# A change to a kernel

A Trainium2 kernel in raw Bass. Each change is traced through the code before it is run; then its result is given, and at the end why.

## The inputs

From the reference program:

~~~python
D_MODEL = 1024
BATCH = 1
SEQ = 256
DEPTH = 2
CHUNK = 64
N_A_LAYERS = max(1, DEPTH // 2)
N_B_LAYERS = DEPTH - N_A_LAYERS
N_HEADS = 16
HEAD_DIM = D_MODEL // N_HEADS
Q_BLOCK = 128
CONV_K = 31
N_EXPERTS = 16
N_GROUPS = 4
EXPERTS_PER_GROUP = N_EXPERTS // N_GROUPS
TOP_K = 2
D_EXPERT = D_MODEL
MOE_BLOCK = 256
ALPHA = (2.0 * DEPTH) ** 0.25
BETA = (8.0 * DEPTH) ** -0.25
LN_EPS = 1e-5
kernel_name = "yoco_conformer_fox_grouped_moe_deepnorm"
_drawn_inputs = setup_inputs
def setup_inputs(seed: int = 0) -> dict:
    key = jax.random.key(seed)
    ks = jax.random.split(key, 32)
    D, H, F, E = D_MODEL, N_HEADS, D_EXPERT, N_EXPERTS
    f32 = jnp.float32
    def nrm(i, shape, scale):
        return jax.random.normal(ks[i], shape, f32) * scale
    w_kvf = jnp.concatenate([
        nrm(20, (D, D), D ** -0.5),
        nrm(21, (D, D), BETA * D ** -0.5),
        nrm(22, (D, H), 0.1 * D ** -0.5)], axis=1)
    return {
        "x": nrm(0, (BATCH, SEQ, D), 1.0),
        "c": nrm(1, (BATCH, D), 1.0),
        "w_ada": nrm(2, (DEPTH, D, 6 * D), 0.1 * D ** -0.5),
        "b_ada": nrm(3, (DEPTH, 6 * D), 0.01),
        "ln_mix_g": 1.0 + nrm(4, (DEPTH, D), 0.02),
        "ln_mix_b": nrm(5, (DEPTH, D), 0.02),
        "ln_ffn_g": 1.0 + nrm(6, (DEPTH, D), 0.02),
        "ln_ffn_b": nrm(7, (DEPTH, D), 0.02),
        "w_pw1": nrm(8, (N_A_LAYERS, D, 2 * D), D ** -0.5),
        "b_pw1": nrm(9, (N_A_LAYERS, 2 * D), 0.01),
        "w_dw": nrm(10, (N_A_LAYERS, CONV_K, 1, D), CONV_K ** -0.5),
        "b_dw": nrm(11, (N_A_LAYERS, D), 0.01),
        "conv_ln_g": 1.0 + nrm(12, (N_A_LAYERS, D), 0.02),
        "conv_ln_b": nrm(13, (N_A_LAYERS, D), 0.02),
        "w_pw2": nrm(14, (N_A_LAYERS, D, D), BETA * D ** -0.5),
        "b_pw2": nrm(15, (N_A_LAYERS, D), 0.01),
        "w_ada_kv": nrm(16, (D, 2 * D), 0.1 * D ** -0.5),
        "b_ada_kv": nrm(17, (2 * D,), 0.01),
        "w_kvf": w_kvf,
        "b_f": 1.0 + 4.0 * jax.random.uniform(ks[23], (H,), f32),
        "w_q": nrm(24, (N_B_LAYERS, D, D), D ** -0.5),
        "w_o": nrm(25, (N_B_LAYERS, D, D), BETA * D ** -0.5),
        "router_w": nrm(26, (D, E), D ** -0.5),
        "router_b": nrm(27, (E,), 0.01),
        "w_gate": nrm(28, (DEPTH, E, D, F), D ** -0.5),
        "w_up": nrm(29, (DEPTH, E, D, F), D ** -0.5),
        "w_down": nrm(30, (DEPTH, E, F, D), BETA * F ** -0.5),
    }
def setup_inputs(seed=0):
    import zlib
    import numpy as np
    out = dict(_drawn_inputs(seed))
    spreads = {}
    factors = {'b_pw1': 3.617, 'conv_ln_g': 3.615, 'b_ada_kv': 4.046}
    for name, (base, spread) in spreads.items():
        noise = np.random.default_rng([zlib.crc32(name.encode()), seed]).standard_normal(out[name].shape)
        drawn = base * np.exp(spread * noise) if base else spread * noise
        out[name] = __import__('jax').numpy.asarray(drawn.astype(out[name].dtype))
    for name, factor in factors.items():
        out[name] = (out[name] * factor).astype(out[name].dtype)
    return out
~~~

## The kernel

This version passes the check below. Parts that the changes do not touch are left out, as marked.

~~~python
# ... lines 1 to 3 stand in the diff
from concourse import mybir
F32 = mybir.dt.float32
I32 = mybir.dt.int32
ALU = mybir.AluOpType
ACT = mybir.ActivationFunctionType
AX = mybir.AxisListType
P = 128
BANK = 512
SLOTS = 32
STRIPS = 4
RING = 8
MASKED = -1e30
LN_EPS = 1e-5
def trunk_kernel(nc, x, c, w_ada, b_ada, ln_mix_g, ln_mix_b, ln_ffn_g, ln_ffn_b,
# ... lines 18 to 20 left out
    DEPTH, E, D, F = w_gate.shape
    SEQ = x.shape[1]
# ... lines 23 to 26 left out
    TT = SEQ // P
    KD = D // P
    KH = KD // 2
# ... lines 30 to 33 left out
    QUART = D // STRIPS
# ... lines 35 to 39 left out
    ADA_G = 4
# ... lines 41 to 47 left out
    L_MOE0 = L_ADA1_G0 + ADA_G
    L_ADA1_G1 = L_MOE0 + 6 * E
    L_WK = L_ADA1_G1 + ADA_G
    L_WV = L_WK + 2
    L_WQ = L_WV + 2
# ... lines 53 to 61 stand in the diff
        return w.rearrange("(h p k) f -> h p k f", h=2, p=P)
    wide_ada = [[w_ada[l, :, g * 2048:(g + 1) * 2048].rearrange("(p j k) f -> j p k f", j=ADA_G, k=2)
# ... lines 64 to 68 left out
    wk_h = long_halves(w_kvf[:, 0:D])
    wv_h = long_halves(w_kvf[:, D:2 * D])
    wq_h = long_halves(w_q[0])
# ... lines 72 to 89 stand in the diff
        colv = sb("colv", [P, KD, NROWS])
        cact = sb("cact", [P, KD])
# ... lines 92 to 96 left out
        ident = sb("ident", [P, P])
        before = sb("before", [P, P])
# ... lines 99 to 119 left out
        r_pos = sb("r_pos", [P, TT, E + 1])
        r_wn = sb("r_wn", [P, TT, E + 1])
        r_s = sb("r_s", [P, TT])
        r_over = sb("r_over", [1, E, SEQ // SLOTS])
        r_n = sb("r_n", [1, E])
        blocks_i = sb("blocks_i", [1, E], I32)
        at = [0]
        def part(n, **kw):
            a = work[:, at[0]:at[0] + n]
# ... lines 129 to 141 stand in the diff
        colrows = part(D)
        brow = part(D)
        SG = part(2 * SEQ, to="p (b t) -> p b t", b=2)
        crstd = part(SEQ)
        taps4 = CV[:, KD - 1, :].rearrange("p (g k m) -> p g k m", g=4, k=KD)
        at[0] = 0
        KT = part(KD * SEQ, to="p (k t) -> p k t", k=KD)
# ... lines 149 to 151 left out
        fe = part(SEQ)
        fl = part(SEQ)
        nfc = part(SEQ)
        hflat = hs[:, :, :].rearrange("p t d -> p (t d)")
        PR = hflat[:, 0:1152].rearrange("p (b n) -> p b n", b=3)
        PRT = hflat[:, 1152:1920].rearrange("p (b n) -> p b n", b=2)
        at[0] = 3 * KD * SEQ
# ... lines 159 to 166 stand in the diff
        c_in = sem("c_in")
# ... lines 168 to 189 left out
        spread_used = sem("spread_used")
        h_ready = sem("h_ready")
# ... lines 192 to 204 left out
        y_ready = sem("y_ready")
        y_read = sem("y_read")
        ln_var = sem("ln_var")
        ln_sd = sem("ln_sd")
        logits_done = sem("logits_done")
# ... lines 210 to 216 left out
        X_summed = sem("X_summed")
# ... lines 218 to 224 stand in the diff
        hhT_copied = sem("hhT_copied")
        GW_turned = sem("GW_turned")
        GWT_copied = sem("GWT_copied")
        down_done = sem("down_done")
        yb_copied = sem("yb_copied")
        k_done = sem("k_done")
        k_copied = sem("k_copied")
        v_done = sem("v_done")
# ... lines 233 to 263 left out
        def stacks(i):
            tile = hs[:, :, :].rearrange("p t d -> p (t d)")
            return tile[:, (i % 2) * D:(i % 2 + 1) * D].rearrange("p (g m c) -> p g m c", g=4, c=32)
# ... lines 267 to 271 left out
        SPREADS0 = 10
# ... lines 273 to 287 stand in the diff
            def load_pair(index, w):
# ... lines 289 to 301 stand in the diff
            load_wide(L_ADA0_G1, wide_ada[0][1])
# ... lines 303 to 306 left out
            load_experts(L_MOE0, 0)
# ... lines 308 to 315 left out
        def _(pool):
# ... lines 317 to 319 left out
            pool.memset(ident[:, :], 0.0).then_inc(consts, 1)
# ... lines 321 to 371 left out
        def _(act):
            def load_bias(tile, w, n, signal):
                for q in range(4):
                    src = w.rearrange("(g q n) -> q g n", g=n, q=4)[q:q + 1]
                    act.dma_start(tile[32 * q:32 * q + 1, :, :], src).then_inc(signal, 16)
            for t in range(TT):
                act.dma_start(xs[:, t, :], x[0, t * P:(t + 1) * P, :]).then_inc(x_in, 16)
            act.wait_ge(mods_zeroed, 3)
            load_bias(modv[0], b_ada[0], 3, mod0_in)
            for r, w in ((0, w_dw[0, :, 0, :]), (ROW_BA, b_pw1.rearrange("o (r d) -> (o r) d", r=2)), (ROW_BDW, b_dw),
                         (ROW_LNG, conv_ln_g), (ROW_LNB, conv_ln_b)):
                act.dma_start(colrows[r:r + w.shape[0], :], w).then_inc(colrows_in, 16)
            act.wait_ge(c_in, 16)
            act.activation(cact[:, :], cact[:, :], ACT.Silu).then_inc(c_acted, 1)
# ... lines 386 to 391 left out
            def copy_hT():
                for b in (0, 2):
                    act.wait_ge(h_turned, 4 * turned[0] + b + 1)
                    act.activation(hT[:, 2 * b:2 * b + 2, :], PS[:, b, :].rearrange("p (k t) -> p k t", k=2),
                                   ACT.Copy).then_inc(hT_copied, 1)
                turned[0] += 1
            norms = [0]
# ... lines 399 to 406 stand in the diff
                    norms[0] += 1
            def moe(l):
                act.wait_ge(lmax_ready, l + 1)
                act.activation(r_ex[:, :, :], r_ex[:, :, :], ACT.Exp).then_inc(lexp_ready, 1)
# ... lines 411 to 442 stand in the diff
            for f in range(KD):
# ... lines 444 to 448 left out
            def take_shifted(n):
# ... lines 450 to 452 left out
                act.activation(shifted(n), PS[:, 1 + n % 3, 0:SHIFTED], ACT.Copy).then_inc(shift_copied, 1)
# ... lines 454 to 497 left out
            def take_o(h):
                act.wait_ge(o_done, h + 1)
                r = HD * (h % 2)
                act.activation(hT[r:r + HD, h // 2, :], PS[r:r + HD, h % 2, 0:SEQ], ACT.Copy).then_inc(o_copied, 1)
# ... lines 502 to 510 left out
            for t in range(TT):
                act.wait_ge(x_done, t + 1)
                act.dma_start(out[0, t * P:(t + 1) * P, :], xs[:, t, :]).then_inc(out_done, 16)
            act.wait_ge(out_done, 16 * TT)
# ... lines 515 to 527 stand in the diff
                    ins.then_inc(half_free, owed[0])
                    owed[0] = 0
            def ada_load(index, j, bank):
                arrived(index + j)
                for kk in range(2):
                    k = 2 * j + kk
# ... lines 534 to 539 left out
                if j < ADA_G - 1:
                    last.then_inc(half_free, 1)
# ... lines 542 to 547 left out
            spreads = [0]
            def spread_row(row, col=None):
                n = spreads[0]
                if n >= 2:
                    pe.wait_ge(spread_used, n - 1)
# ... lines 553 to 558 left out
                spreads[0] += 1
            def spread_mod(tile, v):
                def row(i):
                    q = 2 * (v % 2) + i
                    return 32 * q, tile[32 * q:32 * q + 1, v // 2, :]
                spread_row(row)
# ... lines 565 to 573 stand in the diff
                for b in range(4):
# ... lines 575 to 581 stand in the diff
            def project(index, banks, done=None, chunk_ready=None):
                for h in range(2):
                    arrived(index + h)
                    for kk in range(KH):
                        k = KH * h + kk
                        if chunk_ready is not None:
# ... lines 588 to 595 left out
                    if h == 0 or done is None:
                        last.then_inc(half_free, 1)
# ... lines 598 to 600 left out
            def project_T(index, banks, done):
                for h in range(2):
                    arrived(index + h)
                    for kk in range(KH):
                        k = KH * h + kk
                        for f in range(KD):
                            last = pe.matmul(PS[:, banks + f // 2, (f % 2) * SEQ:(f % 2 + 1) * SEQ],
                                             quarter(index + h, kk, KH)[:, f * P:(f + 1) * P], hT[:, k, :],
                                             start=(k == 0 and f % 2 == 0), stop=(k == KD - 1),
                                             skip_group_check=True)
# ... lines 611 to 624 left out
            def moe(index, l):
# ... lines 626 to 629 left out
                last.then_inc(logits_done, 1)
# ... lines 631 to 648 left out
                        ada_load(L_ADA1_G0, j, B_Y)
# ... lines 650 to 664 stand in the diff
                    for cc in range(2):
# ... lines 666 to 767 stand in the diff
                last.then_inc(y_ready, 1)
            n_pe = ctx.enter_context(pe.register("blocks_pe"))
            pe.reg_mov(n_pe, 0)
            pe.wait_ge(consts, CONSTS)
            pe.wait_ge(c_spread, 1)
# ... lines 773 to 780 left out
            for q in range(4):
                for s in range(4):
                    of_shift = colv[:, :, s:TAPS:4]
                    last = pe.matmul(PS[32 * s:32 * s + 32, 1, 64 * q:64 * (q + 1)].rearrange("p (k m) -> p k m", k=KD)[:, :, 0:of_shift.shape[2]],
                                     ident[:, 32 * q:32 * q + 32], of_shift, start=True, stop=True,
                                     tile_position=(0, 32 * s), skip_group_check=True)
# ... lines 787 to 810 left out
            def shift_u(i):
                f = CONV_PE[i]
                pe.wait_ge(u_ready, f + 1)
                for q in range(4):
# ... lines 815 to 817 left out
                    for s in range(4):
                        last = pe.matmul(PS[32 * s:32 * s + 32, 1 + n % 3, 0:SHIFTED], ident[:, 32 * q:32 * q + 32],
                                         U[:, f, s:s + SHIFTED], start=True, stop=True, tile_position=(0, 32 * s),
                                         skip_group_check=True)
                    last.then_inc(u_shifted, 1)
            def conv_fours(i):
# ... lines 824 to 826 left out
                for m in range(FOURS):
                    for q in range(4):
                        last = pe.matmul(PS[32 * q:32 * q + 32, f, 0:SEQ], stacks(i)[:, q, m, :],
                                         shifted(4 * i + q)[:, 4 * m:4 * m + SEQ], start=(m == 0), stop=(m == FOURS - 1),
                                         tile_position=(0, 32 * q), skip_group_check=True)
# ... lines 832 to 952 left out
        def _(dve):
# ... lines 954 to 958 left out
            turned, adas, spreads, norms, ys = [0], [0], [0], [0], [0]
# ... lines 960 to 965 left out
            def add_ada(tile, g, bank):
                adas[0] += 1
                dve.wait_ge(ada_done, adas[0])
                dve.scalar_tensor_tensor(out=tile[:, g, :], in0=tile[:, g, :], scalar=plus1[:, g:g + 1],
                                         in1=PS[:, bank, :], op0=ALU.add, op1=ALU.add).then_inc(ada_added, 1)
            def spread_banks():
                n = spreads[0]
                dve.wait_ge(spread, n + 1)
                spreads[0] += 1
                b = 4 + 2 * (n % 2)
                return PS[:, b:b + 2, :].rearrange("p b n -> p (b n)")
            def with_row(dst, src, op, done=None):
                row = spread_banks()
                for t in range(TT):
                    last = dve.tensor_tensor(dst[:, t, :], src[:, t, :], row, op)
                    if done is not None:
                        last.then_inc(done, 1)
                if done is not None:
                    return
# ... lines 985 to 994 stand in the diff
            hn = [0]
            def close_sublayer(ada_next=None, done=None):
                ys[0] += 1
                row = spread_banks()
                for t in range(TT):
                    dve.wait_ge(y_read, 2 * (ys[0] - 1) + t + 1)
                    last = dve.tensor_tensor(hs[:, t, :], hs[:, t, :], row, ALU.mult)
                last.then_inc(spread_used, 1)
                dve.wait_ge(spread_used, spreads[0])
# ... lines 1004 to 1029 left out
            def moe(l):
# ... lines 1031 to 1067 left out
                link(dve.tensor_reduce(r_n[:, :], r_over[:, :, :], AX.X, ALU.add))
                link(dve.tensor_scalar(blocks_i[:, :], r_n[:, :], 1.0, None, ALU.max))
                dve.sem_inc(routed, 1)
                if l == 0:
                    add_ada(modv[1], 0, B_Y)
                def slots_of(end_slot):
# ... lines 1074 to 1121 stand in the diff
            link(dve.memset(U[:, :, PAD + SEQ:PAD + SEQ + 1], 0.0))
            dve.wait_ge(consts, CONSTS)
            dve.wait_ge(c_acted, 1)
            dve.tensor_copy(crep[:, :, :], cact[:, :].unsqueeze(2).to_broadcast([P, KD, 32])).then_inc(c_spread, 1)
# ... lines 1126 to 1139 left out
            for step, f, *taps in DVE_STEPS:
# ... lines 1141 to 1146 left out
                first, count = taps
                first = (first,) if isinstance(first, int) else first
                for i in range(count):
                    for fc, j0 in zip(f, first):
                        j = j0 + i
                        if j == 0:
                            dve.wait_ge(u_ready, fc + 1)
                            ins = dve.tensor_scalar(CV[:, fc, :], U[:, fc, 0:SEQ], colv[:, fc, 0:1],
                                                    colv[:, fc, ROW_BDW:ROW_BDW + 1], ALU.mult, ALU.add)
                        else:
                            dve.wait_ge(dchain, tap_done[fc])
                            ins = dve.scalar_tensor_tensor(out=CV[:, fc, :], in0=U[:, fc, j:j + SEQ],
# ... lines 1159 to 1238 left out
def kernel(**inputs):
# ... lines 1240 to 1245 left out
    for name in _INS:
        a = _np.ascontiguousarray(inputs[name])
        arrays[f"in_{name}_dram"] = a
        args.append(nc.dram_tensor(f"in_{name}_dram", a.shape, _mybir.dt.from_np(a.dtype), kind="ExternalInput").ap())
    shape = arrays["in_x_dram"].shape
    args.append(nc.dram_tensor("out_0_dram", shape, _mybir.dt.float32, kind="ExternalOutput").ap())
# ... lines 1252 to 1254 left out
~~~

## The check

Each version is built for the chip and then run in the instruction-level simulator with its race detector on. The run must end, and the outputs must be finite and agree with the reference within bounds. A version can fail by a data race, a semaphore race, a deadlock, NaN or inf, wrong values, a read of memory that it has not written, or a refusal by the build. The simulator fills memory that was never written with NaN and refuses most reads of bytes that still belong to an earlier tile.

## Change 1, to the kernel above

~~~diff
--- before.py
+++ after.py
@@ -1,3 +1,4 @@
+import collections
 import math
 from contextlib import ExitStack
 import concourse.bass as bass
@@ -53,9 +54,25 @@
     L_ADA1_G2 = L_WQ + 2
     L_WO = L_ADA1_G2 + ADA_G
     L_MOE1 = L_WO + 2
-    UNROLL = 4
-    TURN = 6 * UNROLL
-    assert TURN % RING == 0 and E % UNROLL == 0
+    LOADS = L_MOE1 + 6 * E
+    EXTRA = 0
+    home, earlier, visit, opens = [], [], [], {}
+    waiting, last_in, visits = collections.deque(range(RING)), {}, collections.Counter()
+    for i in range(LOADS):
+        l = next((l for l, first in enumerate((L_MOE0, L_MOE1)) if first <= i < first + 6 * E), None)
+        if l is not None and i == (L_MOE0, L_MOE1)[l] + RING:
+            for s in range(RING, RING + EXTRA):
+                waiting.appendleft(s)
+                opens[i + s - RING] = l
+        if l is None:
+            waiting = collections.deque(s for s in waiting if s < RING)
+        s = waiting.popleft()
+        waiting.append(s)
+        home.append(s)
+        earlier.append(None if i in opens else last_in.get(s))
+        last_in[s] = i
+        visits[s] += 1
+        visit.append(visits[s])
     def halves(w):
         return w.rearrange("(h k p) f -> h p k f", h=2, p=P)
     def long_halves(w):
@@ -72,18 +89,20 @@
     wo_h = halves(w_o[0])
     gate_h = w_gate.rearrange("l e (h p k) f -> (l e) h p k f", h=2, p=P)
     up_h = w_up.rearrange("l e (h p k) f -> (l e) h p k f", h=2, p=P)
-    down_h = w_down.rearrange("l e (h p k) f -> (l e) h p k f", h=2, p=P)
+    down_h = w_down.rearrange("l e (h q p c) f -> (l e) h p q c f", h=2, q=2, c=2)
     ctx = ExitStack()
     with ctx:
         def sb(name, shape, dt=F32):
             return ctx.enter_context(nc.sbuf_tensor(name, shape, dt))
         def sem(name):
             return ctx.enter_context(nc.semaphore(name))
+        def slot(index):
+            return ring[:, home[index], :] if home[index] < RING else spare
         ring = sb("ring", [P, RING, KH * D])
         xs = sb("xs", [P, TT, D])
         hs = sb("hs", [P, TT, D])
-        hT = sb("hT", [P, KD, SEQ])
-        work = sb("work", [P, 7168])
+        work = sb("work", [P, 7168 + KD * SEQ])
+        hT = work[:, 7168:7168 + KD * SEQ].rearrange("p (k t) -> p k t", k=KD)
         modv = [sb(f"modv{l}", [P, 3, BANK]) for l in range(DEPTH)]
         modkv = sb("modkv", [P, 1, BANK])
         lnrows = sb("lnrows", [P, D])
@@ -129,13 +148,15 @@
             at[0] += n
             return a.rearrange(kw["to"], **{k: v for k, v in kw.items() if k != "to"}) if kw else a
         Xg = part(QUART)
-        XT = part(QUART, to="p (c s) -> p c s", c=2)
-        hh = part(BANK)
-        hhT = part(KH * 2 * SLOTS, to="p (c s) -> p c s", c=KH)
-        yb = part(BANK)
+        XT = [part(QUART, to="p (c s) -> p c s", c=2) for _ in range(2)]
+        hh = [part(QUART) for _ in range(2)]
+        hhT = [part(QUART, to="p (c s) -> p c s", c=2) for _ in range(2)]
+        yb = [part(QUART) for _ in range(2)]
         G = part(TT * SLOTS, to="p (t s) -> p t s", t=TT)
         GW = part(TT * P, to="p (t r s) -> p t r s", t=TT, r=STRIPS)
-        GWT = part(SEQ)
+        GWT = [part(SEQ) for _ in range(2)]
+        assert at[0] <= 7168 + KD * SEQ - EXTRA * KH * D
+        spare = work[:, 7168 + KD * SEQ - KH * D:7168 + KD * SEQ]
         at[0] = 0
         U = part(KD * (SEQ + PAD + 1), to="p (k t) -> p k t", k=KD)
         CV = part(KD * SEQ, to="p (k t) -> p k t", k=KD)
@@ -159,8 +180,16 @@
         ltok, fq, rmax, nmax, rsum, rinv = (part(TT * HEADS, to="p (t h) -> p t h", t=TT) for _ in range(6))
         PS = ctx.enter_context(nc.psum_tensor("PS", [P, 8, BANK], F32))
         B_GATE, B_UP, B_Y, B_M = 4, 5, 6, 7
-        GU_BANK, X_BANK, GWT_BANK, HT_BANK, DOWN_BANK = 4, 5, 6, 7, 4
-        landed = [sem(f"landed{i}") for i in range(RING)]
+        X_BANK = 6
+        Kind = collections.namedtuple("Kind", "tile gate up hh gw down")
+        def left(bank):
+            return PS[:, bank, 0:QUART]
+        def right(bank):
+            return PS[:, bank, QUART:2 * QUART]
+        ALONE = Kind(1, left(4), left(5), left(7), left(7), left(5))
+        FIRST = Kind(0, left(4), right(4), left(7), left(5), left(7))
+        SECOND = Kind(1, left(5), right(5), left(4), left(7), left(5))
+        landed = [sem(f"landed{i}") for i in range(RING + EXTRA)]
         half_free = sem("half_free")
         consts = sem("consts")
         colrows_in = sem("colrows_in")
@@ -218,7 +247,8 @@
         X_copied = sem("X_copied")
         X_turned = sem("X_turned")
         XT_copied = sem("XT_copied")
-        gate_up_done = sem("gate_up_done")
+        gate_done = sem("gate_done")
+        up_done = sem("up_done")
         sil_ready = sem("sil_ready")
         hh_ready = sem("hh_ready")
         hh_turned = sem("hh_turned")
@@ -273,15 +303,17 @@
         block = ctx.enter_context(nc.Block())
         @block.sync
         def _(sp):
-            def load(index, source, turn=0):
-                if isinstance(turn, int):
-                    if index + 1 > RING:
-                        sp.wait_ge(half_free, index + 1 - RING)
+            def load(index, source):
+                if index in opens:
+                    sp.wait_ge(logits_done, opens[index] + 1)
+                elif earlier[index] is not None:
+                    sp.wait_ge(half_free, earlier[index] + 1)
+                where = slot(index)
+                if len(source.shape) == 3:
+                    where = where.rearrange("p (k f) -> p k f", k=source.shape[1])
                 else:
-                    sp.wait_ge(half_free, turn + (index + 1 - RING))
-                n = source.shape[-2]
-                sp.dma_start(ring[:, index % RING, :].rearrange("p (k f) -> p k f", k=n),
-                             source).then_inc(landed[index % RING], 16)
+                    where = where.rearrange("p (q c f) -> p q c f", q=2, c=2)
+                sp.dma_start(where, source).then_inc(landed[home[index]], 16)
             def load_wide(index, w):
                 for j in range(ADA_G):
                     load(index + j, w[j])
@@ -289,13 +321,10 @@
                 for h in range(2):
                     load(index + h, w[h])
             def load_experts(index, l):
-                with sp.Fori(0, E // UNROLL) as turn:
-                    for i in range(UNROLL):
-                        e = turn * UNROLL + (l * E + i)
-                        for m, (w, h) in enumerate(((gate_h, 0), (up_h, 0), (gate_h, 1), (up_h, 1),
-                                                    (down_h, 0), (down_h, 1))):
-                            load(index + 6 * i + m,
-                                 w[bass.ds(e, 1), h].rearrange("o p k f -> (o p) k f"), turn * TURN)
+                for e in range(E):
+                    for m, w in enumerate((gate_h, up_h, down_h)):
+                        for h in range(2):
+                            load(index + 6 * e + 2 * m + h, w[l * E + e, h])
             sp.dma_start(cact[:, :], c.rearrange("o (p k) -> (o p) k", p=P)).then_inc(c_in, 16)
             load_wide(L_ADA0_G0, wide_ada[0][0])
             load_wide(L_PW1, wide_pw1)
@@ -399,8 +428,11 @@
             def layer_norm_root():
                 act.wait_ge(y_ready, norms[0] // TT + 1)
                 for t in range(TT):
-                    act.activation(hs[:, t, :], PS[:, 2 * t:2 * t + 2, :].rearrange("p b n -> p (b n)"),
-                                   ACT.Copy).then_inc(y_read, 1)
+                    if norms[0] // TT % 2:
+                        y, dst = PS[:, 0:STRIPS, QUART * t:QUART * (t + 1)], hs[:, t, :].rearrange("p (b n) -> p b n", b=STRIPS)
+                    else:
+                        y, dst = PS[:, 2 * t:2 * t + 2, :].rearrange("p b n -> p (b n)"), hs[:, t, :]
+                    act.activation(dst, y, ACT.Copy).then_inc(y_read, 1)
                 for t in range(TT):
                     act.wait_ge(ln_var, norms[0] + 1)
                     act.activation(rstd[:, t:t + 1], mv[:, t, 1:2], ACT.Sqrt, bias=eps[:, 0:1]).then_inc(ln_sd, 1)
@@ -411,32 +443,44 @@
                 def take_x(n):
                     act.wait_ge(X_summed, n)
                     act.activation(Xg, PS[:, X_BANK, 0:QUART], ACT.Copy).then_inc(X_copied, 1)
-                def gate(n):
-                    act.wait_ge(gate_up_done, n)
-                    act.activation(hh[64:P, :], PS[0:64, GU_BANK, :], ACT.Silu).then_inc(sil_ready, 1)
-                def take_result(n):
+                def silu(n, kind):
+                    act.wait_ge(gate_done, n)
+                    act.activation(hh[kind.tile], kind.gate, ACT.Silu).then_inc(sil_ready, 1)
+                def take_hhT(n, kind):
                     act.wait_ge(hh_turned, n)
-                    act.activation(hhT.rearrange("p c s -> p (c s)"), PS[:, HT_BANK, 0:KH * 2 * SLOTS],
-                                   ACT.Copy).then_inc(hhT_copied, 1)
+                    act.activation(hhT[kind.tile].rearrange("p c s -> p (c s)"), kind.hh, ACT.Copy).then_inc(hhT_copied, 1)
+                def take_y(n, kind):
                     act.wait_ge(down_done, n)
-                    act.activation(yb, PS[:, DOWN_BANK, :], ACT.Copy).then_inc(yb_copied, 1)
+                    act.activation(yb[kind.tile], kind.down, ACT.Copy).then_inc(yb_copied, 1)
+                def alone(n, more):
+                    silu(n, ALONE)
+                    if more:
+                        take_x(n + 1)
+                    take_hhT(n, ALONE)
+                    take_y(n, ALONE)
+                    act.reg_add(n_act, n_act, 1)
+                def pair(n, more):
+                    take_x(n + 1)
+                    silu(n, FIRST)
+                    silu(n + 1, SECOND)
+                    if more:
+                        take_x(n + 2)
+                    take_hhT(n, FIRST)
+                    take_hhT(n + 1, SECOND)
+                    take_y(n, FIRST)
+                    take_y(n + 1, SECOND)
+                    act.reg_add(n_act, n_act, 2)
                 act.wait_ge(routed, l + 1)
                 take_x(act.snap(n_act) + 1)
-                with act.Fori(0, E) as e:
-                    blocks = act.value_load(blocks_i[0:1, bass.ds(e, 1)], min_val=1, max_val=SEQ // SLOTS)
+                for e in range(E):
+                    blocks = act.value_load(blocks_i[0:1, e:e + 1], min_val=1, max_val=SEQ // SLOTS)
+                    with act.If(blocks < 2):
+                        alone(act.snap(n_act) + 1, e < E - 1)
                     with act.If(blocks > 1):
-                        with act.Fori(0, blocks - 1):
-                            n = act.snap(n_act) + 1
-                            gate(n)
-                            take_x(n + 1)
-                            take_result(n)
-                            act.reg_add(n_act, n_act, 1)
-                    n = act.snap(n_act) + 1
-                    gate(n)
-                    with act.If(e < E - 1):
-                        take_x(n + 1)
-                    take_result(n)
-                    act.reg_add(n_act, n_act, 1)
+                        with act.If(blocks > 2):
+                            with act.Fori(0, blocks - 2):
+                                alone(act.snap(n_act) + 1, True)
+                        pair(act.snap(n_act) + 1, e < E - 1)
             n_act = ctx.enter_context(act.register("blocks_act"))
             act.reg_mov(n_act, 0)
             copy_hT()
@@ -515,13 +559,9 @@
         @block.tensor
         def _(pe):
             def quarter(index, k, n):
-                return ring[:, index % RING, :].rearrange("p (k f) -> p k f", k=n)[:, k, :]
-            def arrived(index, turn=None):
-                rounds = index // RING
-                if turn is None:
-                    pe.wait_ge(landed[index % RING], 16 * (rounds + 1))
-                else:
-                    pe.wait_ge(landed[index % RING], turn * (16 * TURN // RING) + 16 * (rounds + 1))
+                return slot(index).rearrange("p (k f) -> p k f", k=n)[:, k, :]
+            def arrived(index):
+                pe.wait_ge(landed[home[index]], 16 * visit[index])
             owed = [0]
             def behind(ins):
                 if owed[0]:
@@ -565,9 +605,6 @@
             def spread_ln(r):
                 spread_row(lambda i: (32 * r, lnrows[32 * r:32 * r + 1, i * BANK:(i + 1) * BANK]))
             hs_turned = [0]
-            hs_by_chunk = hs[:, :, :].rearrange("s t (h p k) -> s t h k p", h=2, k=KH)
-            def hs_chunk(t, h, k):
-                return hs_by_chunk[:, t, h, k, :]
             def turn_h():
                 n = hs_turned[0]
                 pe.wait_ge(h_ready, 2 * n + 2)
@@ -575,7 +612,7 @@
                     for k in (2 * b, 2 * b + 1):
                         for t in range(TT):
                             last = pe.transpose(PS[:, b, (k % 2) * SEQ + t * P:(k % 2) * SEQ + (t + 1) * P],
-                                                hs_chunk(t, k // KH, k % KH), ident[:, :])
+                                                hs[:, t, k * P:(k + 1) * P], ident[:, :])
                     last.then_inc(h_turned, 1)
                 hs_turned[0] += 1
                 pe.wait_ge(hT_copied, 4 * (n + 1))
@@ -650,15 +687,19 @@
                 if l == 0:
                     zero_sums()
                     pe.wait_ge(ada_added, 5)
-                def sum_x(n):
+                def leave(ins, gone):
+                    if gone:
+                        ins.then_inc(half_free, gone)
+                def sum_x(n, gone=0):
                     pe.wait_ge(G_built, n)
                     for t in range(TT):
                         for q in range(STRIPS):
-                            chunks = hs_by_chunk[:, t, q // 2, 2 * (q % 2):2 * (q % 2) + 2, :]
                             last = pe.matmul(PS[SLOTS * q:SLOTS * (q + 1), X_BANK, 0:QUART], G[:, t, :],
-                                             chunks, start=(t == 0),
+                                             hs[:, t, q * QUART:(q + 1) * QUART], start=(t == 0),
                                              stop=(t == TT - 1), tile_position=(0, SLOTS * q),
                                              skip_group_check=True)
+                            if t == q == 0:
+                                leave(last, gone)
                     last.then_inc(X_summed, 1)
                 def turn_x(n):
                     pe.wait_ge(X_copied, n)
@@ -666,102 +707,118 @@
                         last = pe.transpose(PS[:, X_BANK, QUART + cc * P:QUART + (cc + 1) * P],
                                             Xg[:, cc * P:(cc + 1) * P], ident[:, :])
                     last.then_inc(X_turned, 1)
-                def gate_up(n, load, turn, frees):
-                    pe.wait_ge(XT_copied, n)
-                    for h in range(2):
-                        arrived(load + 2 * h, turn)
-                        arrived(load + 2 * h + 1, turn)
-                        for kk in range(KH):
-                            q, cc = 2 * h + kk // 2, kk % 2
-                            for strip in range(STRIPS):
-                                half = strip % 2
-                                last = pe.matmul(PS[SLOTS * strip:SLOTS * (strip + 1), GU_BANK, :],
-                                                 XT[:, cc, SLOTS * q:SLOTS * (q + 1)],
-                                                 quarter(load + 2 * h + strip // 2, kk, KH)[:, half * BANK:(half + 1) * BANK],
-                                                 start=(h == 0 and kk == 0), stop=(h == 1 and kk == KH - 1),
-                                                 tile_position=(0, SLOTS * strip), skip_group_check=True)
-                        if h == 0 and frees:
-                            last.then_inc(half_free, 2)
-                    last.then_inc(gate_up_done, 1)
-                def turn_gw_await_hh(n, frees):
+                def strips(load, h, rows, dst, gone=0, signal=None):
+                    arrived(load + h)
+                    for kk in range(KH):
+                        q, cc = 2 * h + kk // 2, kk % 2
+                        for s in range(STRIPS):
+                            last = pe.matmul(dst[SLOTS * s:SLOTS * (s + 1), :], rows[:, cc, SLOTS * q:SLOTS * (q + 1)],
+                                             quarter(load + h, kk, KH)[:, QUART * s:QUART * (s + 1)],
+                                             start=(h == 0 and kk == 0), stop=(h == 1 and kk == KH - 1),
+                                             tile_position=(0, SLOTS * s), skip_group_check=True)
+                            if kk == s == 0:
+                                leave(last, gone)
+                    if signal is not None:
+                        last.then_inc(signal, 1)
+                def turn_hh(n, kind, gone=0):
+                    pe.wait_ge(hh_ready, n)
+                    columns = hh[kind.tile].rearrange("s (p c) -> s c p", c=2)
+                    for cc in range(2):
+                        last = pe.transpose(kind.hh[:, cc * P:(cc + 1) * P], columns[:, cc, :], ident[:, :])
+                        if cc == 0:
+                            leave(last, gone)
+                    last.then_inc(hh_turned, 1)
+                def turn_gw(n, kind, gone=0):
                     pe.wait_ge(GW_built, n)
                     for t in range(TT):
-                        if t == TT - 1:
-                            pe.wait_ge(hh_ready, n)
-                        last = pe.transpose(PS[:, GWT_BANK, t * P:(t + 1) * P],
+                        last = pe.transpose(kind.gw[:, t * P:(t + 1) * P],
                                             GW[:, t, :, :].rearrange("p r s -> p (r s)"), ident[:, :])
-                        if frees and t == 0:
-                            last.then_inc(half_free, 2)
+                        if t == 0:
+                            leave(last, gone)
                     last.then_inc(GW_turned, 1)
-                def turn_hh(n):
-                    for cc in range(KH):
-                        last = pe.transpose(PS[:, HT_BANK, cc * 2 * SLOTS:(cc + 1) * 2 * SLOTS],
-                                            hh[64:P, :].rearrange("s (p k) -> s k p", k=KH)[:, cc, :], ident[64:P, 64:P])
-                    last.then_inc(hh_turned, 1)
-                def down(n, load, turn, frees):
-                    pe.wait_ge(hhT_copied, n)
-                    for h in range(2):
-                        arrived(load + 4 + h, turn)
-                        for kk in range(KH):
-                            for half in range(2):
-                                strip = 2 * half + kk % 2
-                                last = pe.matmul(PS[SLOTS * strip:SLOTS * (strip + 1), DOWN_BANK, :],
-                                                 hhT[:, kk, SLOTS * h:SLOTS * (h + 1)],
-                                                 quarter(load + 4 + h, kk, KH)[:, half * BANK:(half + 1) * BANK],
-                                                 start=(h == 0 and kk < 2), stop=(h == 1 and kk >= KH - 2),
-                                                 tile_position=(0, SLOTS * strip), skip_group_check=True)
-                        if h == 0 and frees:
-                            last.then_inc(half_free, 1)
-                    last.then_inc(down_done, 1)
-                def combine(n, frees):
+                def combine(n, kind):
                     pe.wait_ge(yb_copied, n)
                     pe.wait_ge(GWT_copied, n)
                     for t in range(TT):
-                        for q in range(2):
-                            last = pe.matmul(PS[:, 2 * t + q, :],
-                                             GWT[64 * q:64 * (q + 1), t * P:(t + 1) * P],
-                                             yb[64 * q:64 * (q + 1), :], start=False, stop=False,
-                                             skip_group_check=True)
-                            if frees and t == q == 0:
-                                last.then_inc(half_free, 1)
-                def expert(load, turn, blocks, closes_turn):
-                    with pe.If(blocks > 1):
-                        with pe.Fori(0, blocks - 1):
-                            n = pe.snap(n_pe) + 1
-                            gate_up(n, load, turn, False)
-                            sum_x(n + 1)
-                            turn_gw_await_hh(n, False)
-                            turn_hh(n)
-                            turn_x(n + 1)
-                            down(n, load, turn, False)
-                            combine(n, False)
-                            pe.reg_add(n_pe, n_pe, 1)
-                    n = pe.snap(n_pe) + 1
-                    gate_up(n, load, turn, True)
-                    if closes_turn:
-                        with pe.If(turn < E // UNROLL - 1):
-                            sum_x(n + 1)
+                        for s in range(STRIPS):
+                            pe.matmul(PS[:, s, QUART * t:QUART * (t + 1)],
+                                      GWT[kind.tile][SLOTS * s:SLOTS * (s + 1), t * P:(t + 1) * P],
+                                      yb[kind.tile][SLOTS * s:SLOTS * (s + 1), :], start=False, stop=False,
+                                      tile_position=(SLOTS * s, 0), skip_group_check=True)
+                def open_gate(n, load):
+                    pe.wait_ge(XT_copied, n)
+                    strips(load, 0, XT[0], ALONE.gate)
+                def alone(n, load, frees, more, pending):
+                    if pending:
+                        combine(n - 1, ALONE)
+                    strips(load, 1, XT[0], ALONE.gate, signal=gate_done)
+                    strips(load + 2, 0, XT[0], ALONE.up, gone=2 * frees)
+                    strips(load + 2, 1, XT[0], ALONE.up, gone=frees, signal=up_done)
+                    if more:
+                        sum_x(n + 1, gone=frees)
+                        turn_hh(n, ALONE)
+                        turn_x(n + 1)
                     else:
-                        sum_x(n + 1)
-                    turn_gw_await_hh(n, True)
-                    turn_hh(n)
-                    if closes_turn:
-                        with pe.If(turn < E // UNROLL - 1):
-                            turn_x(n + 1)
+                        turn_hh(n, ALONE, gone=frees)
+                    pe.wait_ge(hhT_copied, n)
+                    strips(load + 4, 0, hhT[1], ALONE.down)
+                    strips(load + 4, 1, hhT[1], ALONE.down, gone=frees, signal=down_done)
+                    turn_gw(n, ALONE, gone=frees)
+                    pe.reg_add(n_pe, n_pe, 1)
+                def pair(n, load, more, pending):
+                    sum_x(n + 1)
+                    if pending:
+                        combine(n - 1, ALONE)
+                    turn_x(n + 1)
+                    strips(load, 1, XT[0], FIRST.gate, signal=gate_done)
+                    pe.wait_ge(XT_copied, n + 1)
+                    strips(load, 0, XT[1], SECOND.gate)
+                    strips(load, 1, XT[1], SECOND.gate, signal=gate_done)
+                    pe.wait_ge(sil_ready, n)
+                    strips(load + 2, 0, XT[0], FIRST.up, gone=2)
+                    pe.wait_ge(sil_ready, n + 1)
+                    strips(load + 2, 0, XT[1], SECOND.up)
+                    strips(load + 2, 1, XT[0], FIRST.up, gone=1, signal=up_done)
+                    strips(load + 2, 1, XT[1], SECOND.up, signal=up_done)
+                    if more:
+                        sum_x(n + 2, gone=1)
+                        turn_hh(n, FIRST)
                     else:
-                        turn_x(n + 1)
-                    down(n, load, turn, True)
-                    combine(n, True)
-                    pe.reg_add(n_pe, n_pe, 1)
+                        turn_hh(n, FIRST, gone=1)
+                    turn_hh(n + 1, SECOND)
+                    if more:
+                        turn_x(n + 2)
+                    turn_gw(n, FIRST)
+                    pe.wait_ge(hhT_copied, n)
+                    strips(load + 4, 0, hhT[0], FIRST.down)
+                    pe.wait_ge(hhT_copied, n + 1)
+                    pe.wait_ge(GWT_copied, n)
+                    strips(load + 4, 0, hhT[1], SECOND.down)
+                    strips(load + 4, 1, hhT[0], FIRST.down, gone=1, signal=down_done)
+                    strips(load + 4, 1, hhT[1], SECOND.down, signal=down_done)
+                    pe.wait_ge(yb_copied, n)
+                    turn_gw(n + 1, SECOND, gone=1)
+                    combine(n, FIRST)
+                    pe.reg_add(n_pe, n_pe, 2)
                 pe.wait_ge(routed, l + 1)
                 first = pe.snap(n_pe) + 1
                 sum_x(first)
                 turn_x(first)
-                with nc.Fori(0, E // UNROLL, engines=bass.OrderedEngineSet([pe.engine]), hint_back_edge=True) as turn:
-                    for i in range(UNROLL):
-                        blocks = pe.value_load(blocks_i[0:1, bass.ds(turn * UNROLL + i, 1)], min_val=1,
-                                               max_val=SEQ // SLOTS)
-                        expert(index + 6 * i, turn, blocks, i == UNROLL - 1)
+                for e in range(E):
+                    load, more, pending = index + 6 * e, e < E - 1, e > 0
+                    blocks = pe.value_load(blocks_i[0:1, e:e + 1], min_val=1, max_val=SEQ // SLOTS)
+                    open_gate(pe.snap(n_pe) + 1, load)
+                    with pe.If(blocks < 2):
+                        alone(pe.snap(n_pe) + 1, load, 1, more, pending)
+                    with pe.If(blocks > 1):
+                        with pe.If(blocks > 2):
+                            with pe.Fori(0, blocks - 2):
+                                alone(pe.snap(n_pe) + 1, load, 0, True, pending)
+                                if not pending:
+                                    combine(pe.snap(n_pe), ALONE)
+                                open_gate(pe.snap(n_pe) + 1, load)
+                        pair(pe.snap(n_pe) + 1, load, more, pending)
+                combine(pe.snap(n_pe), ALONE)
                 for b in range(4):
                     last = pe.matmul(PS[:, b, 0:1], ident[0:1, 1:2].to_broadcast([1, P]), hs[0:1, 0, 0:1],
                                      start=False, stop=True, skip_group_check=True)
@@ -985,10 +1042,18 @@
                 last.then_inc(spread_used, 1)
                 dve.wait_ge(spread_used, spreads[0])
             def modulate():
-                with_row(hs, xs, ALU.mult)
+                def by_chunk(a):
+                    return a.rearrange("s (h p k) -> s h k p", h=2, k=KH)
+                def chunks(t):
+                    return hs[:, t, :].rearrange("s (h k p) -> s h k p", h=2, k=KH)
                 row = spread_banks()
                 for t in range(TT):
-                    dve.tensor_tensor(hs[:, t, :], hs[:, t, :], row, ALU.add).then_inc(h_ready, 1)
+                    last = dve.tensor_tensor(chunks(t), by_chunk(xs[:, t, :]), by_chunk(row), ALU.mult)
+                last.then_inc(spread_used, 1)
+                dve.wait_ge(spread_used, spreads[0])
+                row = spread_banks()
+                for t in range(TT):
+                    dve.tensor_tensor(chunks(t), chunks(t), by_chunk(row), ALU.add).then_inc(h_ready, 1)
                 hn[0] += 2
                 dve.wait_ge(h_ready, hn[0])
                 dve.sem_inc(spread_used, 1)
@@ -1074,48 +1139,61 @@
                     return slot1[:, bass.ds(end_slot, SLOTS)]
                 def build_G(e, end_slot):
                     for t in range(TT):
-                        last = dve.tensor_scalar(G[:, t, :], slots_of(end_slot), r_pos[:, t, bass.ds(e, 1)], None,
+                        last = dve.tensor_scalar(G[:, t, :], slots_of(end_slot), r_pos[:, t, e:e + 1], None,
                                                  ALU.is_equal)
                     last.then_inc(G_built, 1)
                 def build_GW(e, end_slot):
                     slots = slots_of(end_slot).unsqueeze(1).to_broadcast([P, STRIPS, SLOTS])
                     for t in range(TT):
-                        last = dve.tensor_scalar(GW[:, t, :, :], slots, r_pos[:, t, bass.ds(e, 1)],
-                                                 r_wn[:, t, bass.ds(e, 1)], ALU.is_equal, ALU.mult)
+                        last = dve.tensor_scalar(GW[:, t, :, :], slots, r_pos[:, t, e:e + 1],
+                                                 r_wn[:, t, e:e + 1], ALU.is_equal, ALU.mult)
                     last.then_inc(GW_built, 1)
-                def take_xT(n):
+                def take_xT(n, second):
                     dve.wait_ge(X_turned, n)
-                    dve.tensor_copy(XT.rearrange("p c s -> p (c s)"), PS[:, X_BANK, QUART:2 * QUART]).then_inc(XT_copied, 1)
-                def times_up(n):
+                    dve.tensor_copy(XT[second].rearrange("p c s -> p (c s)"), PS[:, X_BANK, QUART:2 * QUART]).then_inc(XT_copied, 1)
+                def times_up(n, kind):
+                    dve.wait_ge(up_done, n)
                     dve.wait_ge(sil_ready, n)
-                    dve.tensor_tensor(hh[64:P, :], hh[64:P, :], PS[64:P, GU_BANK, :], ALU.mult).then_inc(hh_ready, 1)
-                def take_weights(n):
+                    dve.tensor_tensor(hh[kind.tile], hh[kind.tile], kind.up, ALU.mult).then_inc(hh_ready, 1)
+                def take_weights(n, kind):
                     dve.wait_ge(GW_turned, n)
-                    dve.tensor_copy(GWT, PS[:, GWT_BANK, 0:SEQ]).then_inc(GWT_copied, 1)
+                    dve.tensor_copy(GWT[kind.tile], kind.gw).then_inc(GWT_copied, 1)
+                def alone(n, e, slot_end, next_e, next_end):
+                    build_GW(e, slot_end)
+                    if next_e is not None:
+                        build_G(next_e, next_end)
+                    times_up(n, ALONE)
+                    if next_e is not None:
+                        take_xT(n + 1, 0)
+                    take_weights(n, ALONE)
+                    dve.reg_add(n_dve, n_dve, 1)
+                def pair(n, e, slot_end, next_e):
+                    build_G(e, slot_end)
+                    build_GW(e, slot_end - SLOTS)
+                    take_xT(n + 1, 1)
+                    if next_e is not None:
+                        build_G(next_e, SLOTS)
+                    times_up(n, FIRST)
+                    times_up(n + 1, SECOND)
+                    if next_e is not None:
+                        take_xT(n + 2, 0)
+                    take_weights(n, FIRST)
+                    build_GW(e, slot_end)
+                    take_weights(n + 1, SECOND)
+                    dve.reg_add(n_dve, n_dve, 2)
                 dve.wait_ge(routed, l + 1)
                 build_G(0, SLOTS)
-                build_GW(0, SLOTS)
-                take_xT(dve.snap(n_dve) + 1)
-                with dve.Fori(0, E) as e:
-                    blocks = dve.value_load(blocks_i[0:1, bass.ds(e, 1)], min_val=1, max_val=SEQ // SLOTS)
+                take_xT(dve.snap(n_dve) + 1, 0)
+                for e in range(E):
+                    next_e = e + 1 if e < E - 1 else None
+                    blocks = dve.value_load(blocks_i[0:1, e:e + 1], min_val=1, max_val=SEQ // SLOTS)
+                    with dve.If(blocks < 2):
+                        alone(dve.snap(n_dve) + 1, e, SLOTS, next_e, SLOTS)
                     with dve.If(blocks > 1):
-                        with dve.Fori(0, blocks - 1) as j:
-                            n = dve.snap(n_dve) + 1
-                            build_G(e, (j + 2) * SLOTS)
-                            times_up(n)
-                            take_weights(n)
-                            take_xT(n + 1)
-                            build_GW(e, (j + 2) * SLOTS)
-                            dve.reg_add(n_dve, n_dve, 1)
-                    n = dve.snap(n_dve) + 1
-                    with dve.If(e < E - 1):
-                        build_G(e + 1, SLOTS)
-                    times_up(n)
-                    take_weights(n)
-                    with dve.If(e < E - 1):
-                        take_xT(n + 1)
-                        build_GW(e + 1, SLOTS)
-                    dve.reg_add(n_dve, n_dve, 1)
+                        with dve.If(blocks > 2):
+                            with dve.Fori(0, blocks - 2) as j:
+                                alone(dve.snap(n_dve) + 1, e, (j + 1) * SLOTS, e, (j + 2) * SLOTS)
+                        pair(dve.snap(n_dve) + 1, e, blocks * SLOTS, next_e)
             n_dve = ctx.enter_context(dve.register("blocks_dve"))
             dve.reg_mov(n_dve, 0)
             dve.memset(U[:, :, 0:PAD], 0.0)
~~~

### Trace

1. The hunks, in order.
 - Import of `collections`; tables `home`, `earlier`, `visit`, `opens` replace `index % RING` and the turn arithmetic, with `EXTRA = 0`.
 - `down_h` gets row order (h q p c); `hT` moves into `work`, which becomes 9216 wide.
 - MoE tiles are doubled: `XT`, `hh`, `hhT`, `yb`, `GWT`.
 - Banks: X in 6; ALONE, FIRST and SECOND use 4, 5 and 7.
 - `gate_up_done` splits into `gate_done` and `up_done`.
 - SP: experts unrolled, load order gate0 gate1 up0 up1 down0 down1.
 - ACT: `layer_norm_root` reads a new y layout for odd sublayers; `alone` and `pair` are added.
 - PE: `strips`, `turn_hh`, `turn_gw`, `combine`, `alone`, `pair`; `turn_h` reads `hs` contiguously.
 - DVE: `modulate` writes `hs` chunk-permuted; block loops reshaped.

2. Load tables. With `EXTRA = 0`, `range(RING, RING)` is empty and the deque only rotates: home = i % 8, earlier = i - 8, visit = i // 8 + 1. Load 8 waits `half_free` >= 1, load 9 >= 2, as index + 1 - RING gave. `arrived` waits 16 * (i // 8 + 1). Identical to the old numbers.

3. Space. `work` grows by 8192 bytes per partition and the separate `hT` of 8192 bytes goes, so the total is unchanged. MoE parts: 256 + 512 + 512 + 512 + 512 + 64 + 256 + 512 = 3136 floats, below `hT` at 7168. The conv parts, if PAD is 30, take 8*287 + 2048 + 1024 + 1024 + 512 + 256 = 7160, also below it. The later parts are partly left out, but had to fit 7168 before.

4. `hs` layout. `chunks(t)` stores x[h*512 + p*4 + k] at column h*512 + k*128 + p. `turn_h` takes `hs[:, t, k*P:(k+1)*P]`, the same values as the old `hs_chunk(t, k // KH, k % KH)`. `sum_x` takes columns q*256 to q*256+255: h = q//2, k = 2(q%2) + cc, as before. The operand has three free dims (h, k, p); the Trainium skill's page on scalar operands describes the tensor-tensor layout as three 3-D patterns, so it fits. Only `row` is in PSUM. The two-stage `spread_used` wait of `with_row` is reproduced.

5. Gate contraction: `XT[p, cc, 32q+s]`, q = 2h + kk//2, cc = kk%2, is row h*512 + p*4 + kk, matching `gate_h` "(h p k)". Down: `hh` row 32s+slot, column 2p+cc is f = 256s + 2p + cc. `down_h` row is h*512 + q*256 + 2p + c at slice kk = 2q + c. `strips` reads slot block 2h + kk//2, so it matches. The 4-D source takes the else branch in `load`; (c f) is contiguous.

6. y layout. `combine` puts output columns 256s.. of token tile t in bank s, columns 256t... ACT reads `PS[:, 0:STRIPS, QUART*t:QUART*(t+1)]` when `norms[0] // TT` is odd: sublayers 1 and 3, the MoE ones. `norms[0]` does not move inside the first loop. Each bank always meets one row tile (32s) within `combine`; the pages forbid different row tiles in one bank at once. The closing K=1 matmul reaches banks 1 to 3 from row tile 0, right after other row tiles wrote them. The old split gave bank 1 rows 64 to 127 and then row 0 too, so this exposure is not new, but banks 2 and 3 stay a small doubt on hardware.

7. `alone(n)` banks. Gate into bank 4: could silu(n-1) still read it? The earlier `turn_hh` waited `hh_ready`, which follows `sil_ready`. Up into bank 5: ACT's `take_y(n-1)` is closed by `combine`'s `yb_copied`. `turn_hh` into 7: the weights copy is closed by `GWT_copied`. Down into 5 follows DVE's read through `hh_ready`; `turn_gw` into 7 follows `hhT_copied`.

8. `pair(n)` banks. FIRST up (right 4) waits `sil_ready` n; SECOND up (right 5) waits n+1. Start flags: gate in each bank is finished before up's start clears that bank's bits, and data survive. The two up groups interleave but in separate banks. `turn_hh(n+1)` into 4 comes after `hh_ready` n; `turn_gw(n)` into 5 after `hh_ready` n+1. FIRST down into 7 after `hhT_copied` n; SECOND down into 5 after `GWT_copied` n. `turn_gw(n+1)` into 7 is closed by `pe.wait_ge(yb_copied, n)`. The next `open_gate` into 4 follows `hhT_copied` n+1.

9. Bank 6: `sum_x(n+1)` follows a wait on `XT_copied` n; in the pair, `sum_x(n+2)` follows `XT_copied` n+1. `turn_x` waits `X_copied`. On first use, `ada_added` 5 and `routed` release it in layer 0; the layer 1 neighbours are partly left out.

10. SBUF reuse. `XT[0]` is rewritten after X_turned, issued after all up matmuls that read it; matmuls complete in order. `G` is rewritten after `take_xT` of the block that read it. `GW` for n+1 follows `take_weights(n)`. `yb[1]` is written after `down_done` n, which follows `combine(n-1)`; `GWT[1]` likewise after `GW_turned`.

11. Counts with blocks = 1, 2, 4. For 1: `alone` frees 2+1+1+1+1 = 6, each after its last reader. For 2: the pair frees 2 on the first FIRST up, 1 on FIRST up h1 (after SECOND h0), 1 on `sum_x` or `turn_hh`, 1 on FIRST down h1, 1 on `turn_gw(n+1)`: 6. For 4: two `alone` trips free 0, then the pair frees 6. Every `leave` sits on an instruction that carries no other increment.

12. Slots for 4 blocks: G ends 32 (before), 64, 96, then 128 by `build_G(e, slot_end)`. GW ends 32, 64, then 96 and 128. Correct. Combines: expert 0's loop combines after each trip, the pair combines n, and n+1 waits for expert 1 as tile 1, which ALONE names. The last expert is closed by the final `combine`.

13. Deadlock? In a pair, DVE waits X_turned n+1. PE needs G_built n+1, issued first by DVE, and X_copied n+1, ACT's first act. `combine(n-1)` needs only finished work. Then gate, silu, up, `times_up`; `sum_x(n+2)` needs G built before `times_up`; `take_xT(n+2)` precedes `take_weights(n)` on DVE, and PE's `turn_x` precedes `turn_gw`. All advance, with `more` false too.

14. Build risk. Sixteen `value_load`s per layer and many `snap`s per engine are now unrolled; whether registers are recycled is not printed. `Fori(0, blocks - 2)` stands under `blocks > 2`. Removed names such as `GU_BANK` could occur only in left-out lines.

15. Nothing printed fails. The riskiest new access is `turn_gw(n+1, SECOND)` into bank 7 behind ACT's read of FIRST.down, closed by `pe.wait_ge(yb_copied, n)`. A pass is forecast, with register pressure at build the main residue.

Verdict before the run: it passes the check (chance of passing: 82 in 100).

### Result

The version failed with a data race.

~~~text
PsumBankConflict: PSUM bank conflict (core 0): PE WRITE(PS) and the earlier PE WRITE(PS) both use PSUM bank 1, partitions 0-31, and nothing orders them: the earlier instruction is PE instruction #3291 and engine PE is only synchronized with PE instructions through #3277. PSUM collision: two Tensor Engine matmuls from different row tiles (stationary operands at SBUF partitions 32 and 0, tiling mode 32x128) write the same PSUM bank quadrant (partitions 0-127 and 0-127) without ordering. The PE array runs different row tiles of one tiling mode concurrently; on trn2 this is NRT error 1004 (PSUM_COLLISION) at 4 or more fp32 columns per matmul and silently wrong sums at 1-2 columns.
Prior Instruction I-13421 :  PE Matmult out=[dt.float32@PS_set+768:[[4096, 128], [1, 256]]] in=[dt.float32@work_set+296960:[[9216, 32], [1, 256]], dt.float32@work_set+297920:[[9216, 32], [1, 128]]] start_tensor_calc=False stop_tensor_calc=False tile_size=(32, 128) tile_position=(32, 0) 
Current Instruction I-13425 :  PE Matmult out=[dt.float32@PS_set+512:[[4096, 128], [1, 1]]] in=[dt.float32@hs_set:[[2048, 1], [1, 1]], dt.float32@ident_set+1:[[128, 1], [0, 128]]] start_tensor_calc=False stop_tensor_calc=True tile_size=(32, 128) tile_position=(0, 0) 
Prior Instruction Traceback:
  File
~~~

## Trying a fix

Step 6 named this closing matmul. In bank 1 the message's out offset 768 is `combine`'s s=1, t=1 write from partition 32; offset 512 is b=1 from partition 0. Every `b` must use row tile 32b, as `combine` does, so banks 2 and 3 need it too.

~~~diff
--- before.py
+++ after.py
@@ -821,6 +821,7 @@
                 combine(pe.snap(n_pe), ALONE)
                 for b in range(4):
-                    last = pe.matmul(PS[:, b, 0:1], ident[0:1, 1:2].to_broadcast([1, P]), hs[0:1, 0, 0:1],
-                                     start=False, stop=True, skip_group_check=True)
+                    last = pe.matmul(PS[:, b, 0:1], ident[SLOTS * b:SLOTS * b + 1, 1:2].to_broadcast([1, P]),
+                                     hs[SLOTS * b:SLOTS * b + 1, 0, 0:1], start=False, stop=True,
+                                     tile_position=(SLOTS * b, 0), skip_group_check=True)
                 last.then_inc(y_ready, 1)
             n_pe = ctx.enter_context(pe.register("blocks_pe"))
~~~

Each bank b now sees only row tile 32b in `combine` and in the closing matmul, so queue order is enough. Column 1 of `ident` is zero in rows 0, 32, 64 and 96, and `hs` is finite there, so the sums keep their values. No semaphore count or space changes. The residue is a second fault in layer 1, which the stop hid, or in a left-out line. Chance of passing: 85 in 100.

The patched version passed the check.

The run confirms that the collision in bank 1 is gone and that nothing else fails in the simulator; the patched version was not run on a chip. The patch cures the fault and gives up no overlap and no part of the change. The cause says that every `b` "must use row tile 32b". That is one cure; a wait on a semaphore of the last `combine` matmuls before the closing loop would also order the writes.

## Why change 1 failed

The rule that decides the case is in the message, and the PSUM page of the Trainium skill has it too: TensorE writes from different row tiles of one tiling mode may not meet unordered in one bank quadrant.

What protected the kept closing loop before the change was the height of the slices. The old `combine` read `GWT[64 * q:64 * (q + 1), ...]`, a 64-row contraction, beside a closing matmul with a 32-row tile, so the two were likely in different tiling modes.

The fault is also real on a chip: the skill reports error 1004 at four or more columns and wrong sums at 1-2. The pair here is a write of 256 columns and a write of one column.

The trace in hindsight. Step 6 held the fault and dismissed it. It noted "The closing K=1 matmul reaches banks 1 to 3 from row tile 0, right after other row tiles wrote them", then said "this exposure is not new". It compared row positions and not tile sizes; the slice heights in the diff, 64 rows before and 32 after, show that the new pair is in one mode.

Step 6 also left bank 1 out of its remaining doubt, although `b` = 1 is met first. Step 15's "Nothing printed fails" rests on this dismissal and named bank 7 as the riskiest access instead. Step 10's in-order completion holds, but does not order different row tiles within a bank. The patched version keeps the closing loop and passes once its row tiles match, so the loop itself was not the fault.

To carry over. When a change splits matmuls into smaller row tiles, list every later matmul into the same bank with its tile size, its row position and whatever orders it after the earlier writes, including kept one-row closing matmuls. An old pair in different tiling modes gives no cover to a new pair in one mode.
